# A change to a kernel

A Trainium2 kernel in raw Bass. Each change is traced through the code before it is run; then its result is given, and at the end why.

## The inputs

From the reference program:

~~~python
D_MODEL = 1024
BATCH = 1
SEQ = 256
DEPTH = 2
EPS = 1e-6
D_FF = 2816
MLA_HEADS = 8
MLA_Q_LORA = 256
MLA_KV_LORA = 128
MLA_NOPE = 64
MLA_ROPE = 32
MLA_V = 64
MLA_QK = MLA_NOPE + MLA_ROPE
ROPE_BASE = 10000.0
ATTN_BLOCK = 128
GDN_HEADS = 8
GDN_DK = 64
GDN_DV = 64
GDN_CONV = 4
GDN_CHUNK = 64
GDN_QKV_W = GDN_HEADS * (2 * GDN_DK + GDN_DV)
SG_GROUPS = 8
SG_WIDTH = 2048
SG_CHUNK = 128
AB_WIDTHS = (MLA_Q_LORA, MLA_KV_LORA, MLA_ROPE, GDN_QKV_W, GDN_HEADS * GDN_DV, GDN_HEADS, GDN_HEADS)
IN_AB = sum(AB_WIDTHS)
MIX_AB = MLA_HEADS * MLA_V + GDN_HEADS * GDN_DV
kernel_name = "hybrid_mla_gdn_sgmlp_macaron"
_drawn_inputs = setup_inputs
def setup_inputs(seed: int = 0) -> dict:
    key = jax.random.key(seed)
    ks = jax.random.split(key, 24)
    ne = (DEPTH + 1) // 2
    no = DEPTH // 2
    f32 = jnp.float32
    def nrm(k, shape, fan_in):
        return jax.random.normal(k, shape, f32) * (fan_in ** -0.5)
    def gain(k, shape, sd=0.05):
        return 1.0 + sd * jax.random.normal(k, shape, f32)
    dt = jnp.exp(jax.random.uniform(ks[15], (ne, GDN_HEADS), f32, np.log(0.001), np.log(0.1)))
    return {
        "x": jax.random.normal(ks[0], (BATCH, SEQ, D_MODEL), f32),
        "positions": (jnp.arange(SEQ, dtype=jnp.int32)[None, :]
                      + jax.random.randint(ks[1], (BATCH, 1), 0, 1024, jnp.int32)),
        "norm_w": gain(ks[2], (DEPTH, 3, D_MODEL)),
        "ffn_w_gate": nrm(ks[3], (DEPTH, 2, D_MODEL, D_FF), D_MODEL),
        "ffn_w_up": nrm(ks[4], (DEPTH, 2, D_MODEL, D_FF), D_MODEL),
        "ffn_w_down": nrm(ks[5], (DEPTH, 2, D_FF, D_MODEL), D_FF),
        "ab_w_in": nrm(ks[6], (ne, D_MODEL, IN_AB), D_MODEL),
        "mla_q_norm": gain(ks[7], (ne, MLA_Q_LORA)),
        "mla_w_q_b": nrm(ks[8], (ne, MLA_Q_LORA, MLA_HEADS * MLA_QK), MLA_Q_LORA),
        "mla_kv_norm": gain(ks[9], (ne, MLA_KV_LORA)),
        "mla_w_kv_b": nrm(ks[10], (ne, MLA_KV_LORA, MLA_HEADS * (MLA_NOPE + MLA_V)), MLA_KV_LORA),
        "mla_qk_norm_q": gain(ks[11], (ne, MLA_QK)),
        "mla_qk_norm_k": gain(ks[12], (ne, MLA_QK)),
        "gdn_conv_w": nrm(ks[13], (ne, GDN_CONV, GDN_QKV_W), GDN_CONV),
        "gdn_a_log": jnp.log(jax.random.uniform(ks[14], (ne, GDN_HEADS), f32, 1.0, 16.0)),
        "gdn_dt_bias": jnp.log(jnp.expm1(dt)),
        "gdn_out_norm": gain(ks[16], (ne, GDN_DV)),
        "ab_w_out": nrm(ks[17], (ne, MIX_AB, D_MODEL), MIX_AB),
        "sg_w_in": nrm(ks[18], (no, D_MODEL, 2 * SG_WIDTH), D_MODEL),
        "sg_v_norm": gain(ks[19], (no, SG_WIDTH)),
        "sg_w_s": nrm(ks[20], (no, SG_GROUPS, SG_CHUNK, SG_CHUNK), SG_CHUNK),
        "sg_b_s": gain(ks[21], (no, SG_GROUPS, SG_CHUNK), 0.1),
        "sg_w_out": nrm(ks[22], (no, SG_WIDTH, D_MODEL), SG_WIDTH),
    }
def setup_inputs(seed=0):
    import zlib
    import numpy as np
    out = dict(_drawn_inputs(seed))
    spreads = {}
    factors = {'mla_q_norm': 8.0,
     'mla_kv_norm': 4.805,
     'mla_qk_norm_q': 8.0,
     'mla_qk_norm_k': 8.0,
     'sg_v_norm': 9.916,
     'gdn_out_norm': 7.187,
     'sg_b_s': 3.335}
    for name, (base, spread) in spreads.items():
        noise = np.random.default_rng([zlib.crc32(name.encode()), seed]).standard_normal(out[name].shape)
        drawn = base * np.exp(spread * noise) if base else spread * noise
        out[name] = __import__('jax').numpy.asarray(drawn.astype(out[name].dtype))
    for name, factor in factors.items():
        out[name] = (out[name] * factor).astype(out[name].dtype)
    return out
~~~

## The kernel

This version passes the check below. Parts that the changes do not touch are left out, as marked.

~~~python
import numpy as np
import concourse.bass as bass
from concourse import mybir
from contextlib import ExitStack
P = 128
D_MODEL, SEQ, D_FF = 1024, 256, 2816
NT = SEQ // P
KD = D_MODEL // P
KF = D_FF // P
Q_LORA, KV_LORA, NOPE, ROPE, VDIM = 256, 128, 64, 32, 64
QK = NOPE + ROPE
HALF = ROPE // 2
# ... lines 13 to 15 left out
CONV = 4
# ... lines 17 to 21 left out
AW = AB_W + 2 * HEADS
SGW, GROUPS, CG = 2048, 8, 256
EPS = 1e-6
# ... lines 25 to 30 stand in the diff
    q = p % 64
# ... lines 32 to 38 stand in the diff
    ]
    for b in LEVELS:
        up = (q // (2 * b) == i64 // (2 * b)) & ((i64 // b) % 2 == 1) & ((q // b) % 2 == 0)
        parts.append((f"level{b}", up))
    parts.append(("future", np.where(i128 <= p, 0.0, -1.0e30)))
# ... lines 44 to 46 left out
    at, where = 0, {}
# ... lines 48 to 50 left out
    return np.ascontiguousarray(np.concatenate([a.astype(np.float32) for _, a in parts], axis=1)), where
def build_trunk(nc, x, positions, norm_w, w_gate, w_up, w_down, ab_in, q_norm, w_q_b, kv_norm, w_kv_b,
# ... lines 53 to 58 left out
    ds = bass.ds
    def rows(w, k0, kt, c0, cw):
        return w[k0 * P:(k0 + kt) * P, :].rearrange("(k p) n -> p k n", p=P)[:, :, c0:c0 + cw]
    units = []
    def unit(kt, width, *pieces):
        units.append((kt, width, pieces))
        return len(units) - 1
# ... lines 66 to 77 stand in the diff
    def ab_units():
        w = ab_in[0]
        base = len(units)
        for k0 in (0, 4):
            unit(4, AW, (0, rows(w, k0, 4, 0, AB_W)), (AB_W, rows(w, k0, 4, BA0, 2 * HEADS)))
# ... lines 83 to 88 left out
        for k0 in (0, 4):
# ... lines 90 to 94 left out
        base = len(units)
# ... lines 96 to 101 left out
    u_ffn = [0] * 4
    u_ffn[0] = ffn_units(0, 0)
    u_ab = ab_units()
    u_ffn[1] = ffn_units(0, 1)
    u_ffn[2] = ffn_units(1, 0)
    u_sg = sg_units()
    u_ffn[3] = ffn_units(1, 1)
    N_UNITS = len(units)
    arrivals, per_slot = [], [0] * SLOTS
    for j, (_, _, pieces) in enumerate(units):
# ... lines 112 to 115 left out
    with ctx:
        def sb(name, shape, dt=f32):
            return ctx.enter_context(nc.sbuf_tensor(name, shape, dt))
        sems = {}
        def S(name):
            if name not in sems:
                sems[name] = ctx.enter_context(nc.semaphore(name))
            return sems[name]
        X = sb("X", [P, NT, D_MODEL])
        C = sb("C", [P, n_const])
        param_rows = sb("param_rows", [N_ROWS, P])
        param_cols = sb("param_cols", [P, N_ROWS])
        pos_rows = sb("pos_rows", [NT, 2, P])
# ... lines 129 to 135 stand in the diff
            xTh = over.enter_context(nc.sbuf_tensor("xTh", [P, KD, SEQ], f32r))
            xTl = over.enter_context(nc.sbuf_tensor("xTl", [P, KD, SEQ], f32r))
        H1 = KF * SEQ
        XT0 = 2 * H1
        R0 = XT0 + 2 * KD * SEQ
        arena = sb("arena", [P, R0 + 8544])
        def at(off, *dims):
            n = int(np.prod(dims))
            v = arena[:, off:off + n]
            if len(dims) == 2:
                v = v.rearrange("p (a b) -> p a b", b=dims[1])
            if len(dims) == 3:
                v = v.rearrange("p (a b c) -> p a b c", b=dims[1], c=dims[2])
            return v
        cursor = [0]
        def tiny(*dims):
            n = int(np.prod(dims))
            v = small[:, cursor[0]:cursor[0] + n]
            cursor[0] += n
            if len(dims) == 2:
                v = v.rearrange("p (a b) -> p a b", b=dims[1])
            if len(dims) == 3:
                v = v.rearrange("p (a b c) -> p a b c", b=dims[1], c=dims[2])
            return v
        def const(name):
            o, n = const_at[name]
            return C[:, o:o + n]
        normT = param_cols[:, 0:48].rearrange("p (s k) -> p s k", k=KD)
# ... lines 164 to 172 stand in the diff
        v_norm_row = at(R0 + 2048, SGW)
        ws_raw = at(0, GROUPS, P)
        xs = at(0, NT, D_MODEL)
        qTm, kTm = at(0, HEADS, SEQ), at(2048, HEADS, SEQ)
        tmp, k_sq = at(4096, 1536), at(0, NT, HEADS * NOPE)
        scores = at(H1, 3, P)
# ... lines 179 to 188 left out
        (gU, Dec, DecB, Lm, Am, LT, AT) = [at(1024 * i, 1024) for i in range(7)]
        kbe, kt = at(9216, 1024), at(10240, 1024)
        LoffB, M1B = at(1024, 16, P), at(3072, 16, P)
        DB, DTB = at(7168, 16, P), at(R0 + 5472, 16, P)
        kT, qT, qdT, wT = [at(XT0 + 1024 * i, PAIRS, SEQ) for i in range(4)]
        qd = at(R0, NT, 512)
# ... lines 195 to 201 stand in the diff
        qk_ss = tiny(2, NT * HEADS)
        pe_ss = tiny(NT)
        k_pe, rope_tmp = tiny(NT, ROPE), tiny(4, NT, HALF)
        q_scale, q_nscale = tiny(NT, HEADS), tiny(NT, HEADS)
        qkn_q, qkn_k, gdn_w = tiny(QK), tiny(QK), tiny(DK)
# ... lines 207 to 210 left out
        eg = tiny(4, PAIRS)
        smax, nbias, row_sum, rden = tiny(3), tiny(2), tiny(NT, HEADS), tiny(NT, HEADS)
        v_ss = tiny(4)
        B = [ctx.enter_context(nc.psum_tensor(f"B{i}", [P, 512], f32)) for i in range(8)]
        def bc(ap, shape):
# ... lines 216 to 231 stand in the diff
            def load(dst, src, name):
# ... lines 233 to 270 stand in the diff
                sp_.dma_start(out[0, t * P:(t + 1) * P, :], X[:, t, :]).then_inc(S("out_stored"), 16)
            sp_.wait_ge(S("out_stored"), 32)
        @block.gpsimd
        def _(pool):
            def load(dst, src, name):
                pool.dma_start(dst, src).then_inc(S(name), 16)
# ... lines 277 to 298 left out
            mul(qm.rearrange("p t (h d) -> p (t h) d", d=QK), qm.rearrange("p t (h d) -> p (t h) d", d=QK),
                bc(qkn_q.unsqueeze(1), [P, NT * HEADS, QK])).then_inc(S("q_weighted"), 1)
# ... lines 301 to 305 left out
            for t in range(NT):
                mul(k4[:, t, :, 0:NOPE], kv4[:, t, :, 0:NOPE], bc(k_rs[:, t, :].unsqueeze(2), [P, HEADS, NOPE])
                    ).then_inc(S("k_ready"), 1)
                mul(k4[:, t, :, NOPE:QK], bc(k_pe[:, t:t + 1, :], [P, HEADS, ROPE]),
                    bc(k_rs[:, t, :].unsqueeze(2), [P, HEADS, ROPE])).then_inc(S("k_ready"), 1)
# ... lines 311 to 347 left out
            pool.wait_ge(S("x_updated"), 8)
            load(v_norm_row, bc(sg_norm, [P, SGW]), "sg_loaded")
            pool.wait_ge(S("x_updated"), 16)
# ... lines 351 to 354 left out
            for c in range(4):
                pool.wait_ge(S("v_scaled"), c + 1)
                nc.gpsimd.tensor_tensor(V[:, :, 512 * c:512 * c + 512], V[:, :, 512 * c:512 * c + 512],
                                        bc(v_norm_row[:, 512 * c:512 * c + 512].unsqueeze(1), [P, NT, 512]),
                                        ALU.mult).then_inc(S("v_ready"), 1)
# ... lines 360 to 420 stand in the diff
                            (48, conv_w[0].rearrange("j (b p) -> (j b) p", p=P)),
                            (96, q_norm[0].rearrange("(b p) -> b p", p=P)),
                            (98, kv_norm), (99, sg_bs[0])):
                act.dma_start(param_rows[r0:r0 + src.shape[0], :], src).then_inc(S("rows_loaded"), 16)
# ... lines 425 to 429 left out
            A(param_cols[:], B[7][:, 0:N_ROWS], ACT.Copy).then_inc(S("params_ready"), 1)
            act.wait_ge(S("angles"), 1)
            A(sinT, ang, ACT.Sin).then_inc(S("sines"), 1)
            A(cosT, ang, ACT.Sin, scale=0.5).then_inc(S("sines"), 1)
# ... lines 434 to 443 left out
            act.wait_ge(S("unit_done"), b + 2)
            for t in range(NT):
                A(PM[:, t, :], B[t][:, 0:AW], ACT.Copy).then_inc(S("pm_out"), 1)
# ... lines 447 to 454 left out
            def tap(i):
                act.wait_ge(S("unit_done"), C_UNIT[i] + 1)
                if i >= 2:
                    act.wait_ge(S("nt_sums"), i - 1)
                for s in range(2):
                    A(yc[:, i % 2, s, :], B[2 + i % 2][:, 256 * s:256 * s + 256], ACT.Copy,
                      scale=convT[:, 2 * i + s, CONV - 1:CONV]).then_inc(S("tap_done"), 1)
            def conv_silu(i):
                act.wait_ge(S("conv_done"), 2 * i + 2)
                A(yc[:, i % 2, :, :], yc[:, i % 2, :, :], ACT.Silu).then_inc(S("yc_ready"), 1)
            def nt_out(i):
                act.wait_ge(S("nt_sums"), i + 1)
                A(QKVn[i // 2][:, :, 256 * (i % 2):256 * (i % 2) + 256],
                  B[5][:].rearrange("p (t c) -> p t c", t=NT), ACT.Copy).then_inc(S("nt_out"), 1)
# ... lines 469 to 472 left out
            for k in range(3):
                act.wait_ge(S("cT_sums"), 2 if k == 2 else 1)
                A(hTh[:, k, :], (B[4][:, 256 * k:256 * k + 256] if k < 2 else B[5][:, 0:256]), ACT.Copy,
                  scale=(qn_col[:, k:k + 1] if k < 2 else kvn_col)).then_inc(S("cT_hi"), 1)
# ... lines 477 to 481 left out
            act.wait_ge(S("unit_done"), B_UNIT + 1)
            for t in range(NT):
                q0, q1 = (B[6], B[7]) if t == 0 else (B[0], B[1])
                A(qm[:, t, 0:512], q0[:], ACT.Copy).then_inc(S("q_out"), 1)
                A(qm[:, t, 512:768], q1[:, 0:256], ACT.Copy).then_inc(S("q_out"), 1)
            for t in range(NT):
                act.wait_ge(*((S("kv_sums"), 1) if t == 0 else (S("unit_done"), B_UNIT + 2)))
                q0, q1 = (B[4], B[5]) if t == 0 else (B[6], B[7])
                A(kvm[:, t, 0:512], q0[:], ACT.Copy).then_inc(S("kv_out"), 1)
                A(kvm[:, t, 512:1024], q1[:], ACT.Copy).then_inc(S("kv_out"), 1)
# ... lines 492 to 512 left out
            act.wait_ge(S("unit_done"), Z_UNIT + 2)
            for t in range(NT):
                A(SZ[:, t, :], B[t][:], ACT.Silu).then_inc(S("z_out"), 1)
# ... lines 516 to 519 left out
            A(beta, PM[:, :, AB_W:AB_W + HEADS], ACT.Exp, scale=-1.0).then_inc(S("gate_exps"), 1)
            A(gc, egc, ACT.Exp, scale=-1.0).then_inc(S("gate_exps"), 1)
# ... lines 522 to 524 left out
            def qkT_out(i):
                act.wait_ge(S("qkT_sums"), i + 1)
                dst, t, g = (qTm, kTm)[i // 4], i // 2 % 2, i % 2
# ... lines 528 to 532 left out
            for h in range(HEADS):
# ... lines 534 to 543 left out
                A(pT[:, h % 2, :], B[4][:, 0:3 * P], ACT.Copy).then_inc(S("pT_out"), 1)
            act.wait_ge(S("gc_ready"), 1)
            for c in range(2):
                for odd in range(2):
                    r = slice(64 * odd, 64 * odd + 64)
                    src = B[2 + c][r, 32:48].rearrange("p (t q o) -> p t q o", t=NT, o=2)[:, :, :, odd]
                    dst = eg[r].rearrange("p (t c) q -> p t c q", c=2)[:, :, c, :]
                    A(dst, src, ACT.Exp).then_inc(S("eg_ready"), 1)
# ... lines 552 to 554 left out
            A(Dec, Dec, ACT.Exp, scale=-1.0).then_inc(S("dec_exp"), 1)
            for i in range(6):
                act.wait_ge(S("dT_sums"), i + 1)
                A((qT, kT, qdT)[i // 2][:, 2 * (i % 2):2 * (i % 2) + 2, :],
                  B[i % 2][:].rearrange("p (q n) -> p q n", n=SEQ), ACT.Copy).then_inc(S("dT_out"), 1)
# ... lines 560 to 566 left out
            for n in range(5):
                for g in range(4):
# ... lines 569 to 571 left out
                    A(M1B[:, 4 * g:4 * g + 4, :], B[(12 * n + g) % 8][:].rearrange("p (h i) -> p h i", i=P),
                      ACT.Copy).then_inc(S("m1_ready"), 1)
# ... lines 574 to 577 left out
            for n in range(4):
# ... lines 579 to 581 left out
                A(v_new[r, :], B[0][r, :], ACT.Copy).then_inc(S("v_new_ready"), 1)
                act.wait_ge(S("o_sums"), n + 1)
                A(Y[r, t, 512:1024], B[1][r, :], ACT.Copy).then_inc(S("o_out"), 1)
# ... lines 585 to 601 left out
            for c in range(4):
                act.wait_ge(S("unit_done"), b + 2 * c + 2)
                if c == 0:
                    act.wait_ge(S("rstd_ready"), 5)
# ... lines 606 to 624 left out
            for c in range(4):
                act.wait_ge(S("unit_done"), b + 8 + 2 * c + 2)
# ... lines 627 to 630 left out
                for t in range(NT):
                    A(s_buf[:, t, :], B[2 * (c % 2) + t][:], ACT.Gelu, scale=rstd[:, t:t + 1]
                      ).then_inc(S("u_gelu"), 1)
                if c == 0:
                    gate_out(3)
# ... lines 636 to 643 stand in the diff
        @block.vector
        def _(dve):
            TT, TS, STT = nc.vector.tensor_tensor, nc.vector.tensor_scalar, nc.vector.scalar_tensor_tensor
            links = [0]
            def link(ins):
                links[0] += 1
                ins.then_inc(S("dve_chain"), 1)
                dve.wait_ge(S("dve_chain"), links[0])
            def rsqrt(dst, ss, n, inv):
                a, u, y = rs_a[:, 0:n], rs_t[:, 0:n], rs_y[:, 0:n]
                link(TS(u, ss, inv, EPS, ALU.mult, ALU.add))
                TS(a, ss, -0.5 * inv, -0.5 * EPS, ALU.mult, ALU.add).then_inc(S("minus_half"), 1)
# ... lines 656 to 659 left out
                for step in range(3):
                    link(TT(u, y, y, ALU.mult))
                    link(TT(u, u, a, ALU.mult))
                    ins = STT(dst if step == 2 else y, u, 1.5, y, ALU.add, ALU.mult)
                    if step < 2:
# ... lines 665 to 735 stand in the diff
            nc.vector.tensor_copy(pos_rows[:, 1, :], pos_rows[:, 0, :].bitcast(i32)).then_inc(S("pos_float"), 1)
            dve.wait_ge(S("pos_sums"), 1)
            link(nc.vector.tensor_copy(pos_f, B[6][:, 0:NT]))
            fr = const("freq")
            link(TT(ang, bc(pos_f.unsqueeze(2), [P, NT, HALF]), bc(fr.unsqueeze(1), [P, NT, HALF]), ALU.mult))
# ... lines 741 to 749 left out
            TS(ang, ang, edge, -edge, ALU.min, ALU.max).then_inc(S("angles"), 1)
            dve.wait_ge(S("sines"), 2)
            link(TT(cosT, cosT, cosT, ALU.mult))
            TS(cosT, cosT, -2.0, 1.0, ALU.mult, ALU.add).then_inc(S("sines_ready"), 1)
# ... lines 754 to 760 left out
            dve.wait_ge(S("rstd_ready"), 2)
            for t in range(NT):
                TS(xs[:, t, :], X[:, t, :], rstd[:, t:t + 1], None, ALU.mult).then_inc(S("xs_ready"), 1)
# ... lines 764 to 775 left out
            def conv(i):
                for s in range(2):
                    dve.wait_ge(S("tap_done"), 2 * i + 2)
                    src = B[2 + i % 2][:, 256 * s:256 * s + 256]
# ... lines 780 to 788 left out
            for k in range(3):
                dve.wait_ge(S("cT_hi"), (2, 2, 3)[k])
                STT(hTl[:, k, :], (B[4][:, 256 * k:256 * k + 256] if k < 2 else B[5][:, 0:256]),
                    (qn_col[:, k:k + 1] if k < 2 else kvn_col), hTh[:, k, :].bitcast(f32),
                    ALU.mult, ALU.subtract).then_inc(S("cT_lo"), 1)
# ... lines 794 to 824 left out
            TT(r2, v[2], v[3], ALU.add).then_inc(S("q_ready"), 1)
# ... lines 826 to 830 left out
            STT(egc, sp, -1.0, sp, ALU.mult, ALU.max).then_inc(S("a_abs"), 1)
# ... lines 832 to 849 left out
            for h in range(HEADS):
                src = B[6 + h % 2][:, 0:384].rearrange("p (b n) -> p b n", n=P)
# ... lines 852 to 856 left out
                nc.vector.tensor_copy(scores[:, 2, :], src[:, 2, :]).then_inc(S("score_out"), 1)
# ... lines 858 to 860 left out
                TT(nbias, smax[:, 0:2], q_nscale[:, :, h], ALU.mult).then_inc(S("softmax_in"), 1)
# ... lines 862 to 868 left out
            for t in range(NT):
                TT(Y[:, t, 0:512].rearrange("p (h d) -> p h d", d=VDIM),
                   B[t][:].rearrange("p (h d) -> p h d", d=VDIM),
                   bc(rden[:, t, :].unsqueeze(2), [P, HEADS, VDIM]), ALU.mult).then_inc(S("y_mla"), 1)
            gf = gdec.rearrange("p t h -> p (t h)")
            TT(gU.rearrange("p (m j) -> p m j", j=64), bc(gf.unsqueeze(2), [P, M, 64]),
               bc(cumul.unsqueeze(1), [P, M, 64]), ALU.mult).then_inc(S("gu_ready"), 1)
# ... lines 876 to 882 left out
            nc.vector.tensor_copy(rs_a[:, 0:16], gcf).then_inc(S("gc_ready"), 1)
# ... lines 884 to 890 left out
            TS(Dec, Dec, 0.0, None, ALU.max).then_inc(S("dec_diff"), 1)
# ... lines 892 to 910 left out
            for src, mask, dst, clear in ((Lm, "first", DB, "d_clear"), (LT, "level1", DTB, "dt_clear")):
# ... lines 912 to 916 left out
                for r in HC:
                    TT(dst[r, :, r], eye[r, :, :], m3(gU)[r, :, :], ALU.subtract).then_inc(S("d_ready"), 1)
# ... lines 919 to 932 left out
            for n in range(3):
                for odd in range(2):
                    r, e = slice(64 * odd, 64 * odd + 64), slice(64 * odd, 64 * odd + 64)
                    decay = bc(eg[r, n, :].unsqueeze(2), [64, PAIRS, 64])
                    TT(s_dec[r, :, e], state[r, :, e], decay, ALU.mult).then_inc(S("state_decayed"), 1)
# ... lines 938 to 951 left out
            hs = head_ss.rearrange("p (t h) -> p t h", t=NT).unsqueeze(3)
            link(TT(O4, O4, bc(hs, [P, NT, HEADS, DK]), ALU.mult))
            dve.wait_ge(S("z_weighted"), 1)
            TT(Y[:, :, 512:1024], Y[:, :, 512:1024], SZ, ALU.mult).then_inc(S("y_gdn"), 1)
# ... lines 956 to 962 stand in the diff
            ffn(2)
            b = u_sg
            x_lo(XT[4], 4)
            lo(b + 3)
            row_norm(4)
            for c in range(4):
# ... lines 969 to 972 left out
                r4 = v_ss.rearrange("p (t g) -> p t g", g=2).unsqueeze(3)
                TT(v4, v4, bc(r4, [P, NT, 2, CG]), ALU.mult).then_inc(S("v_scaled"), 1)
                lo(b + 2 * c + 5)
# ... lines 976 to 990 stand in the diff
            mm, transpose = nc.tensor.matmul, nc.tensor.transpose
            def split_mm(out_ap, lh, ll, rh, rl, first, last):
                mm(out_ap, lh, rh, start=first, stop=False)
                mm(out_ap, lh, rl, start=False, stop=False)
                return mm(out_ap, ll, rh, start=False, stop=last)
# ... lines 996 to 1027 stand in the diff
                            mm(outs[n], sh[:, kk, tok], wl[:, k, cols[n]], start=False, stop=False)
                        for n in range(2):
                            last = mm(outs[n], sl[:, kk, tok], wh[:, k, cols[n]], start=False, stop=z)
                        if final and z and t == 0:
                            last.then_inc(S("tok0_done"), 1)
                    last.then_inc(S("unit_done"), 1)
            def x_transposes(xi, src, waits):
# ... lines 1035 to 1054 stand in the diff
                    def waits(t):
                        if t == 0:
                            pe.wait_ge(S("x_loaded"), 16)
                else:
# ... lines 1059 to 1089 stand in the diff
            pe.wait_ge(S("pos_float"), 1)
            transpose(B[6][:, 0:NT], pos_rows[:, 1, :], ident[0:NT, 0:NT]).then_inc(S("pos_sums"), 1)
            ffn(0)
# ... lines 1093 to 1095 left out
            x_transposes(XT[1], xs, lambda t: pe.wait_ge(S("xs_ready"), t + 1))
            for u in range(2):
                pe.wait_ge(S("xT_lo"), 8 * XT[1] + 4 * u + 4)
                gemm(b + u, (0, 1), 4 * u, KD, XS)
            def channels(i):
                j = C_UNIT[i]
                wh, wl = slot(j)
# ... lines 1103 to 1105 left out
                for s in range(2):
                    cols = slice(P * s, P * s + P)
# ... lines 1108 to 1110 left out
                last.then_inc(S("unit_done"), 1)
# ... lines 1112 to 1125 left out
            for k in range(3):
                for t in range(NT):
                    dst = B[4][:, 256 * k + P * t:256 * k + P * t + P] if k < 2 else B[5][:, P * t:P * t + P]
# ... lines 1129 to 1135 left out
            wh, wl = slot(B_UNIT)
# ... lines 1137 to 1144 left out
            last.then_inc(S("unit_done"), 1)
            begin(B_UNIT + 1)
            wh, wl = slot(B_UNIT + 1)
            for t in range(NT):
                pe.wait_ge(*((S("q_out"), 2) if t else (S("nt_out"), 1)))
                for n in range(2):
                    tok, c0 = slice(P * t, P * t + P), 512 * n
# ... lines 1152 to 1155 left out
            last.then_inc(S("unit_done"), 1)
# ... lines 1157 to 1167 left out
            for i in range(8):
                src, t, g = (qm, km)[i // 4], i // 2 % 2, i % 2
# ... lines 1170 to 1299 left out
            for n in range(4):
# ... lines 1301 to 1324 left out
                if n < 3:
                    for q in range(PAIRS):
                        last = mm(B[2][:, P * q:P * q + P], kt[r, 512 * t + P * q:512 * t + P * q + P],
                                  v_new[r, P * q:P * q + P], start=True, stop=True)
# ... lines 1329 to 1335 stand in the diff
            ffn(2)
            b = u_sg
            x_transposes(XT[4], X, lambda t: pe.wait_ge(S("x_updated"), 12 + 2 * (t + 1)))
# ... lines 1339 to 1349 left out
            for c in range(8):
                for u in range(2):
                    if c == 0:
                        pe.wait_ge(S("xT_lo"), 8 * XT[4] + 4 * u + 4)
# ... lines 1354 to 1358 left out
                if c == 0:
                    pe.wait_ge(S("ws_masked"), 1)
                    for g in range(GROUPS):
                        last = transpose(B[6 + g // 4][:, P * (g % 4):P * (g % 4) + P], ws_raw[:, g, :], ident)
                        if g % 4 == 3:
                            last.then_inc(S("wsT_sums"), 1)
                elif c <= 4:
# ... lines 1366 to 1381 stand in the diff
        "gdn_a_log", "gdn_dt_bias", "gdn_out_norm", "ab_w_out", "sg_w_in", "sg_v_norm", "sg_w_s",
        "sg_b_s", "sg_w_out"]
def kernel(**inputs):
# ... lines 1385 to 1396 left out
~~~

## The check

Each version is built for the chip and then run in the instruction-level simulator with its race detector on. The run must end, and the outputs must be finite and agree with the reference within bounds. A version can fail by a data race, a semaphore race, a deadlock, NaN or inf, wrong values, a read of memory that it has not written, or a refusal by the build. The simulator fills memory that was never written with NaN and refuses most reads of bytes that still belong to an earlier tile.

## Change 1, to the kernel above

~~~diff
--- before.py
+++ after.py
@@ -25,6 +25,7 @@
 SLOT = 2048
 SLOTS = 4
 LEVELS = (1, 2, 4, 8, 16, 32)
+PAIRS_F = D_FF // 256
 def constants():
     p = np.arange(P)[:, None]
     i64, i128 = np.arange(64)[None, :], np.arange(P)[None, :]
@@ -32,7 +33,7 @@
     parts = [
         ("ident", i128 == p),
         ("cumul", q <= i64),
-        ("ones", np.ones((P, 64))),
+        ("ones", np.ones((P, P))),
         ("causal", i64 <= q),
         ("eye64", i64 == q),
         ("first", (q // 2 == i64 // 2) & (q % 2 == 1) & (i64 % 2 == 0)),
@@ -66,12 +67,9 @@
     def ffn_units(l, s):
         g, u, d = w_gate[l, s], w_up[l, s], w_down[l, s]
         base = len(units)
-        for c in range(5):
+        for c in range(PAIRS_F):
             for w in (g, u):
-                for k0 in (0, 4):
-                    unit(4, 512, (0, rows(w, k0, 4, 512 * c, 512)))
-        for w in (g, u):
-            unit(8, 256, (0, rows(w, 0, 8, 2560, 256)))
+                unit(8, 256, (0, rows(w, 0, 8, 256 * c, 256)))
         for k in range(KF // 2):
             unit(2, 1024, (0, rows(d, 2 * k, 2, 0, 1024)))
         return base
@@ -129,7 +127,7 @@
         raw = sb("raw", [P, SLOTS, SLOT])
         whi = sb("whi", [P, SLOTS, SLOT], f32r)
         wlo = sb("wlo", [P, SLOTS, SLOT], f32r)
-        small = sb("small", [P, 1010])
+        small = sb("small", [P, 1012])
         with ExitStack() as over:
             hTh = over.enter_context(nc.sbuf_tensor("hTh", [P, KF, SEQ], f32r))
             hTl = over.enter_context(nc.sbuf_tensor("hTl", [P, KF, SEQ], f32r))
@@ -164,9 +162,14 @@
         convT = param_cols[:, 48:96].rearrange("p (j b) -> p b j", j=CONV)
         qn_col, kvn_col = param_cols[:, 96:98], param_cols[:, 98:99]
         bsT = param_cols[:, 99:107]
-        ident, cumul, ones64 = const("ident"), const("cumul"), const("ones")
+        ident, cumul, ones128 = const("ident"), const("cumul"), const("ones")
+        ones64 = ones128[:, 0:64]
         s_buf = at(R0, NT, 512)
         h_buf = at(R0 + 1024, NT, 512)
+        gate = at(R0 + 2048, 2, 512)
+        prod = at(R0 + 3072, 2, 512)
+        r_row = at(R0 + 4096, SEQ)
+        r_diag = at(R0 + 4352, NT, P)
         squares = [at(R0, 1024), at(R0 + 1024, 1024)]
         wsT = at(4096, GROUPS, P)
         V = at(R0 + 4096, NT, SGW)
@@ -195,7 +198,7 @@
         state = at(R0 + 1024, PAIRS, P)
         v_new = at(3072, 512)
         s_dec = at(3584, PAIRS, P)
-        sumsq, rstd = tiny(2), tiny(2)
+        sumsq, rstd, half_rstd = tiny(2), tiny(2), tiny(2)
         rs_a, rs_t, rs_y = tiny(32), tiny(32), tiny(32)
         c_ss, c_rs = tiny(4), tiny(4)
         head_ss = tiny(16)
@@ -216,16 +219,16 @@
             return ap.broadcast_to(shape)
         def unit_view(ring, j, kt, width):
             return ring[:, j % SLOTS, 0:kt * width].rearrange("p (k n) -> p k n", n=width)
-        X_BANK = [4, 5, 2, 3]
+        X_BANK = {0: [4, 5, 2, 3], 1: [4, 5, 2, 3], 2: [4, 5, 2, 3], 3: [4, 5, 2, 3], 4: [0, 1, 2, 3],
+                  5: [0, 1, 2, 3], 6: [4, 5, 2, 3]}
         N_LIVE = {"ffn0": 33, "ab": u_ffn[1]}.get(stop_after, N_UNITS)
         FFN_SUB = [0, 2, 3, 5]
-        HT_FREE = 2
         D_BANK = ((6, 7), (0, 1))
+        F_BANK = ((6, 7), (4, 5))
         N_SMALL = 5
         B_UNIT, Z_UNIT = u_ab + 5, u_ab + 10
         C_UNIT = [u_ab + i for i in (2, 3, 4, 7, 8, 9)]
         XT = [0, 1, 3, 4, 5, 6]
-        HT = {0: 0, 2: 11, 3: 22, 4: 33, 5: 41}
         block = ctx.enter_context(nc.Block())
         @block.sync
         def _(sp_):
@@ -233,38 +236,28 @@
                 sp_.dma_start(dst, src).then_inc(S(name), 16)
             load(X[:], x[0].rearrange("(t p) d -> p t d", p=P), "x_loaded")
             load(C[:], const_dram, "const_loaded")
-            def load_unit(j, shift=None):
+            def load_unit(j):
                 kt, width, pieces = units[j]
-                turn = 0 if shift is None else shift[0]
                 if j >= SLOTS:
-                    sp_.wait_ge(S("lo_ready"), turn * SLOTS + (j - SLOTS + 1))
-                for c0, src in (pieces if shift is None else [(0, shift[1])]):
+                    sp_.wait_ge(S("lo_ready"), j - SLOTS + 1)
+                for c0, src in pieces:
                     dst = unit_view(raw, j, kt, width)[:, :, c0:c0 + src.shape[2]]
                     sp_.dma_start(dst, src).then_inc(S(f"raw_loaded{j % SLOTS}"), 16)
-            def ffn_loads(base, l, s):
-                for j in range(base, base + 4):
+            def ffn_loads(base):
+                for j in range(base, base + 33):
                     load_unit(j)
-                with sp_.Fori(0, 4) as turn:
-                    i = 4
-                    for w in (w_gate, w_up):
-                        for k0 in (0, 4):
-                            src = w[l, s, k0 * P:(k0 + 4) * P, :].rearrange("(k p) n -> p k n", p=P)
-                            load_unit(base + i, (turn, src[:, :, ds(turn * 512 + 512, 512)]))
-                            i += 1
-                for j in range(base + 20, base + 33):
-                    load_unit(j)
-            ffn_loads(u_ffn[0], 0, 0)
+            ffn_loads(u_ffn[0])
             if stop_after == "ffn0":
                 pass
             else:
                 for j in range(u_ab, u_ab + 16):
                     load_unit(j)
             if stop_after not in ("ffn0", "ab"):
-                ffn_loads(u_ffn[1], 0, 1)
-                ffn_loads(u_ffn[2], 1, 0)
+                ffn_loads(u_ffn[1])
+                ffn_loads(u_ffn[2])
                 for j in range(u_sg, u_sg + 24):
                     load_unit(j)
-                ffn_loads(u_ffn[3], 1, 1)
+                ffn_loads(u_ffn[3])
             n_x = {"ffn0": 1, "ab": 2}.get(stop_after, 6)
             for t in range(NT):
                 sp_.wait_ge(S("x_updated"), 4 * (n_x - 1) + 2 * (t + 1))
@@ -360,61 +353,51 @@
         @block.scalar
         def _(act):
             A = nc.scalar.activation
-            def hi(j, turn=0):
+            def hi(j):
                 if j >= N_LIVE:
                     return
                 kt, width, _ = units[j]
-                act.wait_ge(S(f"raw_loaded{j % SLOTS}"), turn * 16 + 16 * arrivals[j])
+                act.wait_ge(S(f"raw_loaded{j % SLOTS}"), 16 * arrivals[j])
                 if j >= SLOTS:
-                    act.wait_ge(S("unit_done"), turn * SLOTS + (j - SLOTS + 1))
+                    act.wait_ge(S("unit_done"), j - SLOTS + 1)
                 A(whi[:, j % SLOTS, 0:kt * width], raw[:, j % SLOTS, 0:kt * width], ACT.Copy
                   ).then_inc(S("hi_ready"), 1)
             def x_hi(xi, norm=None):
                 for k in range(KD):
                     act.wait_ge(S("xT_sums"), 4 * xi + k // 2 + 1)
-                    A(xTh[:, k, :], B[X_BANK[k // 2]][:, 256 * (k % 2):256 * (k % 2) + 256], ACT.Copy,
+                    A(xTh[:, k, :], B[X_BANK[xi][k // 2]][:, 256 * (k % 2):256 * (k % 2) + 256], ACT.Copy,
                       scale=1.0 if norm is None else normT[:, norm, k:k + 1]).then_inc(S("xT_hi"), 1)
             def x_squares(s):
                 for t in range(NT):
                     if s > 0:
                         act.wait_ge(S("x_updated"), 4 * (s - 1) + 2 * (t + 1))
                     A(squares[t], X[:, t, :], ACT.Square, accum_out=sumsq[:, t:t + 1]).then_inc(S("x_squared"), 1)
-            def hT_hi(done, k0, n_blocks, turn=None):
-                for b in range(0, n_blocks, 2):
-                    act.wait_ge(S("hT_sums"), (0 if turn is None else turn * 2) + (done + b // 2 + 1))
-                    dst = hTh[:, k0 + b:k0 + b + 2, :] if turn is None else hTh[:, ds(turn * 4 + b, 2), :]
-                    A(dst, B[4 + b // 2][:].rearrange("p (b n) -> p b n", n=SEQ), ACT.Copy
-                      ).then_inc(S("hT_hi"), 1)
-            def silu_gate(f, c, width, turn=0):
-                act.wait_ge(S("unit_done"), turn * SLOTS + u_ffn[f] + (4 * c + 2 if c < 5 else 21))
-                if c == 0:
-                    act.wait_ge(S("rstd_ready"), FFN_SUB[f] + 1)
-                else:
-                    act.wait_ge(S("h_ready"), turn * 2 + (12 * f + 2 * c))
-                for t in range(NT):
-                    A(s_buf[:, t, 0:width], B[t][:, 0:width], ACT.Silu, scale=rstd[:, t:t + 1]
-                      ).then_inc(S("silu_done"), 1)
+            def sg_hT_hi(c):
+                for bank in range(2):
+                    act.wait_ge(S("sgT_sums"), 2 * c + bank + 1)
+                    A(hTh[:, 4 * c + 2 * bank:4 * c + 2 * bank + 2, :],
+                      B[4 + bank][:].rearrange("p (b n) -> p b n", n=SEQ), ACT.Copy).then_inc(S("sgT_hi"), 1)
+            def silu_gate(f, c):
+                n = PAIRS_F * f + c
+                act.wait_ge(S("gate_scaled"), n + 1)
+                A(gate[:, c % 2, :], gate[:, c % 2, :], ACT.Silu).then_inc(S("silu_done"), 1)
+            def prod_hi(f, c):
+                n = PAIRS_F * f + c
+                act.wait_ge(S("prod_ready"), n + 1)
+                A(hTh[:, 2 * c:2 * c + 2, :], prod[:, c % 2, :].rearrange("p (b n) -> p b n", n=SEQ), ACT.Copy
+                  ).then_inc(S("prod_hi"), 1)
             def ffn(f):
                 s, base = FFN_SUB[f], u_ffn[f]
                 x_hi(XT[s], s)
                 hi(base + 3)
                 x_squares(s)
-                hi(base + 4)
-                silu_gate(f, 0, 512)
-                for j in (5, 6, 7):
-                    hi(base + j)
-                with act.Fori(0, 4) as turn:
-                    hi(base + 8, turn)
-                    silu_gate(f, 1, 512, turn)
-                    hi(base + 9, turn)
-                    hT_hi(HT[s], 0, 4, turn)
-                    hi(base + 10, turn)
-                    hi(base + 11, turn)
-                silu_gate(f, 5, 256)
-                hi(base + 24)
-                hT_hi(HT[s] + 8, 16, 4)
-                hi(base + 25)
-                hT_hi(HT[s] + 10, 20, 2)
+                act.wait_ge(S("r_sums"), f + 1)
+                A(r_row, B[6][:, 0:SEQ], ACT.Copy).then_inc(S("r_row_ready"), 1)
+                for c in range(PAIRS_F):
+                    hi(base + 2 * c + 4)
+                    silu_gate(f, c)
+                    hi(base + 2 * c + 5)
+                    prod_hi(f, c)
                 for j in range(26, 36):
                     hi(base + j)
             for r0, src in ((0, norm_w.rearrange("l s (k p) -> (l s k) p", p=P)),
@@ -636,8 +619,8 @@
                 hi(b + 8 + 2 * c + 4)
                 hi(b + 8 + 2 * c + 5)
                 if c >= 1:
-                    hT_hi(HT[4] + 2 * (c - 1), 4 * (c - 1), 4)
-            hT_hi(HT[4] + 6, 12, 4)
+                    sg_hT_hi(c - 1)
+            sg_hT_hi(3)
             for j in range(20, 27):
                 hi(b + j)
             ffn(3)
@@ -665,71 +648,74 @@
                         link(ins)
                 return ins
             halves = [0]
-            def lo(j, turn=0):
+            def lo(j):
                 if j >= N_LIVE:
                     return
                 kt, width, _ = units[j]
-                dve.wait_ge(S("hi_ready"), turn * SLOTS + (j + 1))
+                dve.wait_ge(S("hi_ready"), j + 1)
                 n = kt * width
                 TT(wlo[:, j % SLOTS, 0:n], raw[:, j % SLOTS, 0:n], whi[:, j % SLOTS, 0:n].bitcast(f32),
                    ALU.subtract).then_inc(S("lo_ready"), 1)
             def x_lo(xi, norm=None):
                 for k in range(KD):
                     dve.wait_ge(S("xT_hi"), 8 * xi + 2 * (k // 2) + 2)
-                    STT(xTl[:, k, :], B[X_BANK[k // 2]][:, 256 * (k % 2):256 * (k % 2) + 256],
+                    STT(xTl[:, k, :], B[X_BANK[xi][k // 2]][:, 256 * (k % 2):256 * (k % 2) + 256],
                         1.0 if norm is None else normT[:, norm, k:k + 1], xTh[:, k, :].bitcast(f32),
                         ALU.mult, ALU.subtract).then_inc(S("xT_lo"), 1)
             def row_norm(s):
                 dve.wait_ge(S("x_squared"), 2 * s + 2)
                 rsqrt(rstd, sumsq, 2, 1.0 / D_MODEL).then_inc(S("rstd_ready"), 1)
-            def hT_lo(done, k0, n_blocks, turn=None):
-                for b in range(0, n_blocks, 2):
-                    dve.wait_ge(S("hT_hi"), (0 if turn is None else turn * 2) + (done + b // 2 + 1))
-                    if turn is None:
-                        dst, top = hTl[:, k0 + b:k0 + b + 2, :], hTh[:, k0 + b:k0 + b + 2, :]
-                    else:
-                        dst, top = hTl[:, ds(turn * 4 + b, 2), :], hTh[:, ds(turn * 4 + b, 2), :]
-                    TT(dst, B[4 + b // 2][:].rearrange("p (b n) -> p b n", n=SEQ), top.bitcast(f32),
-                       ALU.subtract).then_inc(S("hT_lo"), 1)
-            def up_product(f, c, width, turn=0):
-                dve.wait_ge(S("unit_done"), turn * SLOTS + u_ffn[f] + (4 * c + 4 if c < 5 else 22))
-                for t in range(NT):
-                    dve.wait_ge(S("silu_done"), turn * 2 + (12 * f + 2 * c + t + 1))
-                    STT(h_buf[:, t, 0:width], B[2 + t][:, 0:width], rstd[:, t:t + 1], s_buf[:, t, 0:width],
-                        ALU.mult, ALU.mult).then_inc(S("h_ready"), 1)
-            def x_update(s, end_unit, factor):
+            def sg_hT_lo(c):
+                for bank in range(2):
+                    dve.wait_ge(S("sgT_hi"), 2 * c + bank + 1)
+                    m = slice(4 * c + 2 * bank, 4 * c + 2 * bank + 2)
+                    TT(hTl[:, m, :], B[4 + bank][:].rearrange("p (b n) -> p b n", n=SEQ), hTh[:, m, :].bitcast(f32),
+                       ALU.subtract).then_inc(S("sgT_lo"), 1)
+            def scale_gate(f, c):
+                dve.wait_ge(S("unit_done"), u_ffn[f] + 2 * c + 1)
+                if c == 0:
+                    dve.wait_ge(S("r_row_ready"), f + 1)
+                TT(gate[:, c % 2, :].rearrange("p (b n) -> p b n", n=SEQ),
+                   B[2 * (c % 2)][:].rearrange("p (b n) -> p b n", n=SEQ),
+                   bc(r_row.unsqueeze(1), [P, 2, SEQ]), ALU.mult).then_inc(S("gate_scaled"), 1)
+            def product(f, c):
+                n = PAIRS_F * f + c
+                dve.wait_ge(S("unit_done"), u_ffn[f] + 2 * c + 2)
+                dve.wait_ge(S("silu_done"), n + 1)
+                TT(prod[:, c % 2, :], B[2 * (c % 2) + 1][:], gate[:, c % 2, :], ALU.mult
+                   ).then_inc(S("prod_ready"), 1)
+            def prod_lo(f, c):
+                n = PAIRS_F * f + c
+                dve.wait_ge(S("prod_hi"), n + 1)
+                TT(hTl[:, 2 * c:2 * c + 2, :], prod[:, c % 2, :].rearrange("p (b n) -> p b n", n=SEQ),
+                   hTh[:, 2 * c:2 * c + 2, :].bitcast(f32), ALU.subtract).then_inc(S("prod_lo"), 1)
+            def x_update(s, end_unit, factor, banks):
                 dve.wait_ge(S("tok0_done"), s + 1)
                 for t in range(NT):
                     if t:
                         dve.wait_ge(S("unit_done"), end_unit)
                     for n in range(2):
                         xv = X[:, t, 512 * n:512 * n + 512]
-                        STT(xv, B[D_BANK[t][n]][:], factor, xv, ALU.mult, ALU.add).then_inc(S("x_updated"), 1)
+                        STT(xv, B[banks[t][n]][:], factor[t], xv, ALU.mult, ALU.add).then_inc(S("x_updated"), 1)
             def ffn(f):
                 s, base = FFN_SUB[f], u_ffn[f]
                 x_lo(XT[s], s)
                 lo(base + 3)
                 row_norm(s)
-                for j in (4, 5, 6):
-                    lo(base + j)
-                up_product(f, 0, 512)
-                lo(base + 7)
-                with dve.Fori(0, 4) as turn:
-                    lo(base + 8, turn)
-                    lo(base + 9, turn)
-                    hT_lo(HT[s], 0, 4, turn)
-                    lo(base + 10, turn)
-                    up_product(f, 1, 512, turn)
-                    lo(base + 11, turn)
-                lo(base + 24)
-                hT_lo(HT[s] + 8, 16, 4)
-                up_product(f, 5, 256)
-                lo(base + 25)
-                hT_lo(HT[s] + 10, 20, 2)
+                dve.wait_ge(S("rstd_ready"), s + 1)
+                for t in range(NT):
+                    TS(r_diag[:, t, :], ident, rstd[:, t:t + 1], None, ALU.mult).then_inc(S("r_diag_ready"), 1)
+                link(TS(half_rstd, rstd, 0.5, None, ALU.mult))
+                for c in range(PAIRS_F):
+                    scale_gate(f, c)
+                    lo(base + 2 * c + 4)
+                    product(f, c)
+                    lo(base + 2 * c + 5)
+                    prod_lo(f, c)
                 for j in range(26, 36):
                     lo(base + j)
-                x_update(s, base + 33, 0.5)
-            nc.vector.memset(rs_a, 0.0).then_inc(S("hT_lo"), HT_FREE)
+                x_update(s, base + 33, [half_rstd[:, t:t + 1] for t in range(NT)], F_BANK)
+            link(nc.vector.memset(rs_a, 0.0))
             for j in range(3):
                 lo(j)
             dve.wait_ge(S("pos_loaded"), 16)
@@ -956,7 +942,7 @@
             x_lo(2)
             for j in range(16, 19):
                 lo(b + j)
-            x_update(1, b + 16, 1.0)
+            x_update(1, b + 16, [1.0, 1.0], D_BANK)
             if stop_after == "ab":
                 return
             ffn(1)
@@ -976,15 +962,15 @@
             for c in range(4):
                 lo(b + 8 + 2 * c + 4)
                 if c >= 1:
-                    hT_lo(HT[4] + 2 * (c - 1), 4 * (c - 1), 4)
+                    sg_hT_lo(c - 1)
                 dve.wait_ge(S("u_gelu"), 2 * c + 2)
                 dve.wait_ge(S("gate_ready"), 4 * c + 4)
                 TT(h_buf, s_buf, V[:, :, 512 * c:512 * c + 512], ALU.mult).then_inc(S("y_ready"), 1)
                 lo(b + 8 + 2 * c + 5)
-            hT_lo(HT[4] + 6, 12, 4)
+            sg_hT_lo(3)
             for j in range(20, 27):
                 lo(b + j)
-            x_update(4, b + 24, 1.0)
+            x_update(4, b + 24, [1.0, 1.0], D_BANK)
             ffn(3)
         @block.tensor
         def _(pe):
@@ -996,32 +982,34 @@
             def slot(j):
                 kt, width, _ = units[j]
                 return unit_view(whi, j, kt, width), unit_view(wlo, j, kt, width)
-            def begin(j, turn=0):
-                pe.wait_ge(S("lo_ready"), turn * SLOTS + (j + 1))
-            def gemm(j, banks, k0, k_all, srcs, turn=0):
+            def begin(j):
+                pe.wait_ge(S("lo_ready"), j + 1)
+            def gemm(j, banks, k0, k_all, srcs):
                 kt, width, _ = units[j]
                 wh, wl = slot(j)
                 sh, sl = srcs
-                begin(j, turn)
+                begin(j)
                 for k in range(kt):
                     for t in range(NT):
                         tok = slice(P * t, P * t + P)
                         last = split_mm(B[banks[t]][:, 0:width], sh[:, k0 + k, tok], sl[:, k0 + k, tok],
                                         wh[:, k, :], wl[:, k, :], k0 + k == 0, k0 + k == k_all - 1)
                 last.then_inc(S("unit_done"), 1)
-            def down(base, n_units, srcs, done_before=0, upto=None):
+            def down(base, n_units, srcs, banks, done_before=0, upto=None, hidden=None):
                 sh, sl = srcs
                 for i in range(done_before, n_units if upto is None else upto):
                     j = base + i
                     wh, wl = slot(j)
                     begin(j)
+                    if hidden is not None:
+                        pe.wait_ge(S("prod_lo"), hidden + i + 1)
                     final = i == n_units - 1
                     order = [(k, t) for t in range(NT) for k in range(2)] if final else \
                             [(k, t) for k in range(2) for t in range(NT)]
                     for k, t in order:
                         kk, tok = 2 * i + k, slice(P * t, P * t + P)
                         a, z = kk == 0, kk == 2 * n_units - 1
-                        outs = [B[D_BANK[t][n]][:] for n in range(2)]
+                        outs = [B[banks[t][n]][:] for n in range(2)]
                         cols = [slice(0, 512), slice(512, 1024)]
                         for n in range(2):
                             mm(outs[n], sh[:, kk, tok], wh[:, k, cols[n]], start=a, stop=False)
@@ -1035,20 +1023,32 @@
                 for t in range(NT):
                     waits(t)
                     for k in range(KD):
-                        last = transpose(B[X_BANK[k // 2]][:, 256 * (k % 2) + P * t:256 * (k % 2) + P * t + P],
+                        last = transpose(B[X_BANK[xi][k // 2]][:, 256 * (k % 2) + P * t:256 * (k % 2) + P * t + P],
                                          src[:, t, P * k:P * k + P], ident)
                         if t == NT - 1 and k % 2:
                             last.then_inc(S("xT_sums"), 1)
-            def h_transposes(n_blocks, banks_read, turn=0):
-                for bank in range(n_blocks // 2):
-                    pe.wait_ge(S("hT_lo"), turn * 2 + (HT_FREE + banks_read + bank + 1))
+            def sg_h_transposes(c):
+                for bank in range(2):
+                    if c:
+                        pe.wait_ge(S("sgT_lo"), 2 * (c - 1) + bank + 1)
                     for i in range(2):
                         for t in range(NT):
                             f = P * (2 * bank + i)
                             last = transpose(B[4 + bank][:, 256 * i + P * t:256 * i + P * t + P],
                                              h_buf[:, t, f:f + P], ident)
-                    last.then_inc(S("hT_sums"), 1)
+                    last.then_inc(S("sgT_sums"), 1)
             XS, HS = (xTh, xTl), (hTh, hTl)
+            def blocks(j, bank, xi=None):
+                wh, wl = slot(j)
+                begin(j)
+                for s in range(2):
+                    cols = slice(P * s, P * s + P)
+                    for k in range(KD):
+                        if xi is not None and s == 0:
+                            pe.wait_ge(S("xT_lo"), 8 * xi + max(k + 1, 2))
+                        last = split_mm(B[bank][:, 256 * s:256 * s + 256], wh[:, k, cols], wl[:, k, cols],
+                                        xTh[:, k, :], xTl[:, k, :], k == 0, k == KD - 1)
+                last.then_inc(S("unit_done"), 1)
             def ffn(f):
                 s, base = FFN_SUB[f], u_ffn[f]
                 if s == 0:
@@ -1059,31 +1059,20 @@
                     def waits(t):
                         pe.wait_ge(S("x_updated"), 4 * (s - 1) + 2 * (t + 1))
                 x_transposes(XT[s], X, waits)
-                for i, banks in ((0, (0, 1)), (2, (2, 3))):
-                    for u in range(2):
-                        pe.wait_ge(S("xT_lo"), 8 * XT[s] + (4 * u + 4 if i == 0 else 8))
-                        gemm(base + i + u, banks, 4 * u, KD, XS)
-                with pe.Fori(0, 4) as turn:
-                    pe.wait_ge(S("silu_done"), turn * 2 + (12 * f + 2))
-                    gemm(base + 4, (0, 1), 0, KD, XS, turn)
-                    gemm(base + 5, (0, 1), 4, KD, XS, turn)
-                    pe.wait_ge(S("h_ready"), turn * 2 + (12 * f + 2))
-                    h_transposes(4, HT[s] - 2, turn)
-                    gemm(base + 6, (2, 3), 0, KD, XS, turn)
-                    gemm(base + 7, (2, 3), 4, KD, XS, turn)
-                pe.wait_ge(S("silu_done"), 12 * f + 10)
-                gemm(base + 20, (0, 1), 0, KD, XS)
-                pe.wait_ge(S("h_ready"), 12 * f + 10)
-                h_transposes(4, HT[s] + 6)
-                gemm(base + 21, (2, 3), 0, KD, XS)
-                pe.wait_ge(S("silu_done"), 12 * f + 12)
-                pe.wait_ge(S("hT_lo"), HT_FREE + HT[s] + 10)
-                down(base + 22, 11, HS, upto=2)
-                pe.wait_ge(S("h_ready"), 12 * f + 12)
-                h_transposes(2, HT[s] + 8)
-                down(base + 22, 11, HS, done_before=2, upto=10)
-                pe.wait_ge(S("hT_lo"), HT_FREE + HT[s] + 11)
-                down(base + 22, 11, HS, done_before=10)
+                for c in range(PAIRS_F):
+                    n = PAIRS_F * f + c
+                    if c >= 2:
+                        pe.wait_ge(S("gate_scaled"), n - 1)
+                    blocks(base + 2 * c, 2 * (c % 2), XT[s] if c == 0 else None)
+                    if c == 0:
+                        pe.wait_ge(S("r_diag_ready"), 2 * f + 2)
+                        for t in range(NT):
+                            last = mm(B[6][:, P * t:P * t + P], ones128, r_diag[:, t, :], start=True, stop=True)
+                        last.then_inc(S("r_sums"), 1)
+                    if c >= 2:
+                        pe.wait_ge(S("prod_ready"), n - 1)
+                    blocks(base + 2 * c + 1, 2 * (c % 2) + 1)
+                down(base + 22, 11, HS, F_BANK, hidden=PAIRS_F * f)
             pe.wait_ge(S("const_loaded"), 16)
             pe.wait_ge(S("rows_loaded"), 80)
             transpose(B[7][:, 0:N_ROWS], param_rows[:], ident[0:N_ROWS, 0:N_ROWS]).then_inc(S("param_sums"), 1)
@@ -1329,7 +1318,7 @@
                     last.then_inc(S("s_sums"), 1)
             x_transposes(2, Y, lambda t: pe.wait_ge(S("y_gdn"), 1))
             pe.wait_ge(S("xT_lo"), 24)
-            down(b + 12, 4, XS)
+            down(b + 12, 4, XS, D_BANK)
             if stop_after == "ab":
                 return
             ffn(1)
@@ -1366,16 +1355,16 @@
                     gates(c - 1)
                 else:
                     pe.wait_ge(S("y_ready"), c - 4)
-                    h_transposes(4, HT[4] + 2 * (c - 5) - 2)
+                    sg_h_transposes(c - 5)
             pe.wait_ge(S("gate_ready"), 16)
             pe.wait_ge(S("u_gelu"), 8)
-            pe.wait_ge(S("hT_lo"), HT_FREE + HT[4] + 6)
-            down(b + 16, 8, HS, upto=2)
+            pe.wait_ge(S("sgT_lo"), 6)
+            down(b + 16, 8, HS, D_BANK, upto=2)
             pe.wait_ge(S("y_ready"), 4)
-            h_transposes(4, HT[4] + 4)
-            down(b + 16, 8, HS, done_before=2, upto=6)
-            pe.wait_ge(S("hT_lo"), HT_FREE + HT[4] + 8)
-            down(b + 16, 8, HS, done_before=6)
+            sg_h_transposes(3)
+            down(b + 16, 8, HS, D_BANK, done_before=2, upto=6)
+            pe.wait_ge(S("sgT_lo"), 8)
+            down(b + 16, 8, HS, D_BANK, done_before=6)
             ffn(3)
 _INS = ["x", "positions", "norm_w", "ffn_w_gate", "ffn_w_up", "ffn_w_down", "ab_w_in", "mla_q_norm",
         "mla_w_q_b", "mla_kv_norm", "mla_w_kv_b", "mla_qk_norm_q", "mla_qk_norm_k", "gdn_conv_w",
~~~

### Trace

1. The diff in order.
- Constants: `PAIRS_F` = 11; "ones" grows from 64 to 128 columns.
- `ffn_units`: 22 gate/up units of kt 8, width 256, then 11 down units, still 33.
- `small`: 1010 to 1012. New views: `gate` R0+2048..3072, `prod` R0+3072..4096, `r_row` R0+4096..4352, `r_diag` R0+4352..4608. `half_rstd` is new.
- `X_BANK` becomes per transpose set. `F_BANK` is (6,7),(4,5). `HT` and `HT_FREE` go.
- Sync: plain loads replace the `Fori` loops.
- ACT: `r_row` copy, `silu_gate`, `prod_hi`, `sg_hT_hi`.
- DVE: `r_diag`, `half_rstd`, `scale_gate`, `product`, `prod_lo`, `sg_hT_lo`; `x_update` takes factors and banks.
- PE: `blocks`, an `r_sums` matmul in B[6], `down` with `hidden`, `sg_h_transposes`.

2. Space, in bytes per partition. X 8192, C (ident 128, cumul 64, ones 128, causal 64, eye64 64, first 64, six levels 384, future 128, tril128 128, and freq taken as 16 columns: 1168) 4672, `param_rows` 512, `param_cols` at 107 rows 428, `pos_rows` 1024, three rings 98304, `small` 4048. R0 = 11264 + 4096 = 15360, so the arena is 23904 words = 95616. The sum is 212796 against about 208 KiB. The definitions of tril128, of freq and of N_ROWS are left out, but the growth is only 264 bytes. `tiny` grows by exactly 2 columns, as does `small`. Nothing printed shows an overflow.

3. Are the new operands legal? `mm(B[6][:, P*t:...], ones128, r_diag[:, t, :])` is fp32 SBUF into PSUM, K = M = N = 128. It sums diag(rstd), so B[6][p, token] = rstd[token] on every partition, which suits features on partitions. `scale_gate` and `product` each take one PSUM input and one from SBUF; the Trainium skill on PSUM allows one PSUM tensor input. The matmul in `blocks` streams 256 columns. Its s=1 group starts in the same bank only after s=0 has ended, so the cleared bits hurt no open sum. Closed.

4. Can ring slots deadlock? Unit base+2c+4 needs `unit_done` through base+2c, which is the gate unit of trip c. At c=0, `hi(base+4)` waits for base+1, given by `blocks(base)`. `hi(base+5)` waits for base+2, given by the up unit; that one waits on `r_diag_ready`, which DVE issues before `scale_gate`. At c=5, the PE wait `prod_ready` >= n-1 asks for product 3. At c=10, `hi(24)` and `hi(25)` need units 20 and 21. `down` unit 22 needs `lo(22)`, issued at c=9, and `prod_lo` >= 11f+1. Unit 26 needs unit 22 finished. Every wait points backward.

5. PSUM banks 0 to 3. Trip c=2 writes bank 0 after `gate_scaled` >= n-1, meaning c=0 was scaled, and bank 1 after `prod_ready` >= n-1. For xi=4, transposes sit in banks 0 to 3 while `blocks` at c=0 writes bank 0. It first waits for `8 * xi + max(k + 1, 2)` = 34, so both halves of bank 0 have been read. At k=7 the wait is 40, freeing banks 1 to 3. The `max(..., 2)` closes this one.

6. Banks 4 to 7. B[6] holds the r sums until ACT copies them. `down` overwrites B[6] only after `prod_lo`, which follows `gate_scaled`, which waited on `r_row_ready`. `x_update` may still read 4 and 5 for t=1 when the next t=0 transposes start. After `ffn(1)` those use xi=4, banks 0 to 3; after `ffn(2)`, xi=5, the same. After `ffn(0)`, `xs_ready` follows `rstd_ready` 2, which follows `x_squared` 4 and so `x_updated` 4. Clean.

7. `gate`, `prod`, `hTh` among themselves. Does `scale_gate` at c=2 overwrite gate[0] while ACT uses it? `product` at c=0 waited on `silu_done` for c=0, so ACT is done, and its own read is complete too: `prod_lo` at c=0 waits on `prod_hi`, which ACT issues only after `prod_ready`. `prod_lo` waits on `prod_hi`, so prod[c%2] has no ACT reader left at c+2. Closed.

8. Who else owns the new arena ranges? The old FFN used `s_buf` at R0..1024, `h_buf` at R0+1024..2048 and `squares` over the same 2048 columns. The new views go above R0+2048. `V = at(R0 + 4096, NT, SGW)` overlaps `r_row` and `r_diag`, but its own fill in the sg phase comes after `ffn(2)`; its DVE reads there end in `y_ready`, and DVE waits on `sgT_hi`, which follows from it, before `ffn(3)`'s `r_diag`.

Another overlap is `v_norm_row = at(R0 + 2048, SGW)`: R0+2048..R0+4096, which is exactly `gate` plus `prod`. When is it written? The pool does `pool.wait_ge(S("x_updated"), 8)` then `load(v_norm_row, bc(sg_norm, [P, SGW]), "sg_loaded")`. Each sub adds 4 to `x_updated`: `ffn(0)` reaches 4, ab reaches 8, `ffn(1)` 12, `ffn(2)` 16. The load is therefore issued as ab ends, before `ffn(1)` and `ffn(2)`. That prefetch suited the old FFN buffers, which stopped at R0+2048.

9. Does anything order that DMA against the new writes? In `ffn(1)` at c=0, `scale_gate` waits for `unit_done` >= u_ffn[1]+1 and `r_row_ready` >= 2, then writes gate[0] = R0+2048..2560. Those waits go back to `x_updated` 6 and 8, `xT_lo`, `hi_ready`, `lo_ready`, the ring loads and `rstd_ready`. None is `sg_loaded`. `silu_gate`, `product` and `prod_hi` wait on `gate_scaled`, `unit_done`, `silu_done` and `prod_ready` alone. By the Trainium skill on DMA, only a wait on the completion semaphore shows that the data has landed. The DMA's write and DVE's write to R0+2048..2560 are thus unordered, and so are the DMA and ACT's in-place Silu, and the DMA and `product`'s write at R0+3072.

10. What if the DMA always lands early? Then 22 trips of `ffn(1)` and `ffn(2)` overwrite the row, and the pool's `bc(v_norm_row[:, 512 * c:...])` multiply reads gate and product values where the sg norm belongs. Nothing printed reloads it. Wrong values lie behind the race on such a schedule.

11. Remaining places. `sgT_sums`, `sgT_hi` and `sgT_lo` count 2 per c: `sg_h_transposes(c)` waits 2(c-1)+bank+1, and `down` waits 6, with kk up to 11 covered, then 8, with kk up to 15 covered. `half_rstd` is linked before use. These hold.

12. Ranking: the build and `ffn(0)` and ab show no fault. The first fault met is at the start of `ffn(1)`: the prefetch DMA into `v_norm_row` against `gate` and `prod`, with no ordering on any schedule. The overwritten norm values would show only later. The forecast is a data race.

Verdict before the run: it fails with a data race (chance of passing: 3 in 100).

### Result

The version failed with a data race.

~~~text
RaceCondition: Single-core race (core 0)
WRITE(arena) without proper synchronization with prior op WRITE(arena) that updates sg_loaded to 16, but this WRITE only waited on sg_loaded >= 0. The prior op is SDMA packets on SWDGE queue 0 (qPoolDynamic) engines 0,1,2,3,4,5,6,7,8,9,10,11,12,13,14,15 (#5 on engine 0).
Prior Instruction I-503 :  PL DMACopy wait:S[x_updated]>=8 out=[dt.float32@arena_set+17408:[[23904, 128], [1, 2048]]] in=[dt.float32@in_sg_v_norm_set:[[0, 128], [1, 2048]]] queue=qPoolDynamic mode=Copy oob_is_err=True cce_op=AluOpType.bypass single_packet=False ant_dge_precooked=False  update:S[sg_loaded]+=16
Current Instruction I-2617 : DVE TensorTensor wait:S[r_row_ready]>=2 out=[dt.float32@arena_set+17408:[[23904, 128], [1, 512]]] in=[dt.float32@B0_set:[[512, 128], [1, 512]], dt.float32@arena_set+19456:[[23904, 128], [0, 2], [1, 256]]] op=AluOpType.mult  update:S[gate_scaled]++1
~~~

## Trying a fix

Steps 8 and 9 found this. Arena offset 17408 is R0+2048: I-503 is the `v_norm_row` prefetch at `x_updated` 8, I-2617 is `scale_gate` at c=0 of `ffn(1)`. Moving `gate` and `prod` into the old FFN's 2048 columns cures it and keeps the prefetch.

~~~diff
--- before.py
+++ after.py
@@ -167,6 +167,6 @@
         s_buf = at(R0, NT, 512)
         h_buf = at(R0 + 1024, NT, 512)
-        gate = at(R0 + 2048, 2, 512)
-        prod = at(R0 + 3072, 2, 512)
+        gate = at(R0, 2, 512)
+        prod = at(R0 + 1024, 2, 512)
         r_row = at(R0 + 4096, SEQ)
         r_diag = at(R0 + 4352, NT, P)
~~~

`v_norm_row` keeps R0+2048 to R0+4096 to itself through `ffn(1)` and `ffn(2)`. The new overlap is with `squares`: its writes precede `x_squared`, `rstd_ready` and `r_row_ready`, hence `gate` and `prod`; the next squares wait for `x_updated`, after their last readers. `s_buf` and `h_buf` serve the sg phase only. No count or space total changes. What remains is a fault in `ffn(1)` or later that the race hid, in sg's left-out lines for instance. Chance of passing: 85 in 100.

The patched version passed the check.

The pass confirms that `gate` and `prod`, placed apart from `v_norm_row`, no longer race; it was one simulator run, and the patched version was not run on a chip. The patch cures the fault, adds no wait and gives up nothing of the change or the prefetch. The forecast's "The new overlap is with `squares`" is too narrow: `gate` also shares columns with `qd`, and `prod` with `state`. The writes of `qd` and `state` stand in left-out lines, so their order against the FFN phases is borne out only by the run.

## Why change 1 failed

The deciding rule comes from the message and from the Trainium skill on DMA: only the full completion count shows that the data landed. Before the change no wait on it was needed in `ffn(1)` and `ffn(2)`, because the printed FFN scratch (`squares`, `s_buf`, `h_buf`) ended where the row begins. A chip would be harmed (not run): a late DMA corrupts the gate or product, and an early one leaves the norm row overwritten.

The trace in hindsight. The forecast was right. Step 8 decided it, by laying the prefetched row over the new scratch and dating its load; step 9 named the very pair of writes and the missing wait. Both hold.

Step 2 rests partly on left-out lines for tril128, freq and `N_ROWS`. Step 6's chain for `xs_ready` needs the unseen call of `x_squares(1)`. Step 8's account of when `V` is filled and read also leans on left-out lines; `r_row` and `r_diag` still lie over `V` in the patched version, and its pass settles that doubt for the simulator.

The second fault of step 10, the norm row overwritten by 22 trips, is absent from the patched version, whose `gate` and `prod` end at R0+2048.

To carry over. When a change places new scratch in a hand-laid arena, list every view over those columns, with the wait at which each prefetch DMA into them is issued and its last reader. A prefetched row is live from issue to last read, even across phases that never name it.
